# A change to a kernel

A Trainium2 kernel in raw Bass. Each change is traced through the code before it is run; then its result is given, and at the end why.

## The inputs

From the reference program:

~~~python
D_MODEL = 1024
BATCH = 1
SEQ = 512
DEPTH = 1
CHUNK = 64
Q_BLOCK = 128
FOX_HEADS = 8
FOX_HEAD_DIM = 64
FOX_WIDTH = FOX_HEADS * FOX_HEAD_DIM
DIFF_HEADS = 4
DIFF_HALF_DIM = 64
DIFF_HEAD_DIM = 2 * DIFF_HALF_DIM
DIFF_WIDTH = DIFF_HEADS * DIFF_HEAD_DIM
MIX_WIDTH = FOX_WIDTH + DIFF_WIDTH
IN_COLS = 3 * FOX_WIDTH + FOX_HEADS + 3 * DIFF_WIDTH
PEER_HEADS = 8
PEER_N_KEYS = 128
PEER_N_EXPERTS = PEER_N_KEYS * PEER_N_KEYS
PEER_HALF_DIM = 128
PEER_QUERY_DIM = 2 * PEER_HALF_DIM
PEER_TOPK = 16
PEER_TOKEN_BLOCK = 128
RMS_EPS = 1e-6
kernel_name = "hybrid_fox_diffattn_peer_block"
_drawn_inputs = setup_inputs
def setup_inputs(seed: int = 0) -> dict:
    key = jax.random.key(seed)
    ks = jax.random.split(key, 17)
    f32 = jnp.float32
    n = lambda k, shape, sc: jax.random.normal(k, shape, f32) * sc
    return {
        "x": n(ks[0], (BATCH, SEQ, D_MODEL), 1.0),
        "norm1_g": 1.0 + n(ks[1], (DEPTH, D_MODEL), 0.02),
        "w_in": n(ks[2], (DEPTH, D_MODEL, IN_COLS), D_MODEL ** -0.5),
        "b_f": 2.5 + n(ks[3], (DEPTH, FOX_HEADS), 0.5),
        "lambda_q1": n(ks[4], (DEPTH, DIFF_HALF_DIM), 0.1),
        "lambda_k1": n(ks[5], (DEPTH, DIFF_HALF_DIM), 0.1),
        "lambda_q2": n(ks[6], (DEPTH, DIFF_HALF_DIM), 0.1),
        "lambda_k2": n(ks[7], (DEPTH, DIFF_HALF_DIM), 0.1),
        "subln_g": 1.0 + n(ks[8], (DEPTH, DIFF_HEAD_DIM), 0.02),
        "w_out": n(ks[9], (DEPTH, MIX_WIDTH, D_MODEL), MIX_WIDTH ** -0.5),
        "norm2_g": 1.0 + n(ks[10], (DEPTH, D_MODEL), 0.02),
        "peer_w_q": n(ks[11], (DEPTH, D_MODEL, PEER_HEADS * PEER_QUERY_DIM), D_MODEL ** -0.5),
        "peer_sub_keys": n(ks[12], (DEPTH, PEER_HEADS, 2, PEER_N_KEYS, PEER_HALF_DIM), PEER_HALF_DIM ** -0.5),
        "peer_u": n(ks[13], (DEPTH, PEER_N_EXPERTS, D_MODEL), D_MODEL ** -0.5),
        "peer_v": n(ks[14], (DEPTH, PEER_N_EXPERTS, D_MODEL), 0.5),
        "final_g": 1.0 + n(ks[15], (D_MODEL,), 0.02),
    }
def setup_inputs(seed=0):
    import zlib
    import numpy as np
    out = dict(_drawn_inputs(seed))
    spreads = {}
    factors = {}
    for name, (base, spread) in spreads.items():
        noise = np.random.default_rng([zlib.crc32(name.encode()), seed]).standard_normal(out[name].shape)
        drawn = base * np.exp(spread * noise) if base else spread * noise
        out[name] = __import__('jax').numpy.asarray(drawn.astype(out[name].dtype))
    for name, factor in factors.items():
        out[name] = (out[name] * factor).astype(out[name].dtype)
    return out
~~~

## The kernel

This version passes the check below. Parts that the changes do not touch are left out, as marked.

~~~python
import math
from contextlib import ExitStack
import concourse.bass as bass
from concourse import mybir
F32 = mybir.dt.float32
I32 = mybir.dt.int32
U32 = mybir.dt.uint32
ALU = mybir.AluOpType
ACT = mybir.ActivationFunctionType
AX = mybir.AxisListType.X
P = 128
HALF_BANK = 256
BANK = 512
EPS = 1e-6
BIG = 1e30
HUGE = 3e38
LAMBDA_INIT = 0.8 - 0.6 * math.exp(-0.3 * 0)
GROUPS = [[0], [1, 2, 3]]
SEQ_TILES = 4
HOST_HEADS = 7
SHARE_ATTEND = [1.5, 2.2, 3.3, 4.4]
SHARE_ROWS = (3.6, 3.6)
SHARE_COLS = (1.0, 2.2)
EARLY_HEADS = 3
TURN_LAG, VALUES_LAG = 3, 4
JOINS = 3
COLS = 4
U_RING = 4
V_RING = 4
W_RING = 2
EARLY_PLACES = 6
EARLY_SLABS = 18
FORE_PLACES = 4
WARM_UPS = 12
S_RING = 6
LATE_HEADS = 4
LATE_EVERY = 5
BEHIND = 2
FOX = 512
def weight_slabs(w_in, w_out, peer_w_q, heads):
    def rows(a):
        return a.reshape(-1, P, a.shape[1]).transpose(1, 0, 2).reshape(P, -1)
    starts = [base + c for base in (0, FOX, 2 * FOX, 3 * FOX + heads, 4 * FOX + heads, 5 * FOX + heads)
              for c in range(0, FOX, HALF_BANK)]
    d = w_out.shape[0]
    return ([rows(w_in[:, c:c + HALF_BANK]) for c in starts]
            + [rows(w_out[r:r + BANK, c:c + BANK]) for r in range(0, d, BANK) for c in range(0, d, BANK)]
            + [rows(peer_w_q[:, c:c + HALF_BANK]) for c in range(0, peer_w_q.shape[1], HALF_BANK)]
            + [rows(w_in[:, 3 * FOX:3 * FOX + heads])])
def build(nc, x, x_cols, gain_cols, first_halves, slabs, f_cols, b_f, lambda_q1, lambda_k1, lambda_q2, lambda_k2, subln_g,
          norm2_g, sub_cols, peer_u, peer_v, peer_uv, final_g, out):
    _, SEQ, D = x.shape
    KC = D // P
    FH = b_f.shape[1]
    HD = lambda_q1.shape[1]
    DH = subln_g.shape[1]
    NDH = D // 2 // DH
    FW = FH * HD
    TILES = SEQ // P
    K1 = P
    PH = sub_cols.shape[1] // (2 * P)
    TOPK = 16
    SLAB = HALF_BANK
    CHUNK = 64
    slopes = [2.0 ** (-8.0 * (i + 1) / NDH) for i in range(NDH)]
    HEADS = TILES * PH
# ... lines 67 to 72 left out
    N_IN, N_OUT = len(in_kinds), (D // BANK) ** 2
    VALUE_SLABS = [s for s in range(len(in_kinds)) if in_kinds[s][0] == "vb"]
    ITEMS = FH + NDH
    MAPS = FH + 2 * NDH
    def maps_of(item):
        return [item] if item < FH else [FH + 2 * (item - FH), FH + 2 * (item - FH) + 1]
    def item_of(m):
        return m if m < FH else FH + (m - FH) // 2
    def items_of(half):
        return range(FH) if half == 0 else range(FH, ITEMS)
    def run_of(g, half):
        return [(t, it) for t in GROUPS[g] for it in items_of(half)]
    def steps_of(g, half):
        return len(run_of(g, half)) + VALUES_LAG
    def at_step(g, half, step):
        run = run_of(g, half)
        return run[step] if 0 <= step < len(run) else None
# ... lines 90 to 94 left out
    map_no = {tm: i for i, tm in enumerate(map_list)}
    def joined_no(t, item):
        return NDH * t + item - FH
    def parts_of(g, s):
        return list(range(len(GROUPS[g]))) if in_rows(g, s) else [0, 1]
    def turned(g, s):
        return len(GROUPS[g]) == 1 and in_kinds[s][0] not in ("va", "vb")
    def in_rows(g, s):
        return in_kinds[s][0] in ("va", "vb") or turned(g, s)
    def projections(g, lo, hi):
        ps = []
        for s in range(lo, hi):
            ps += [("project", g, s, q) for q in parts_of(g, s)]
            if s > 0 and turned(g, s - 1) and s > lo:
                ps += [("turn", g, s - 1)]
        assert not turned(g, hi - 1)
        return ps
# ... lines 112 to 126 left out
    def woven(a, b):
        def placed(ps):
            total, at, out = sum(share(p) for p in ps), 0.0, []
            for p in ps:
                at += share(p)
                out.append((at / total, p))
            return out
        return [p for _, p in sorted(placed(a) + placed(b), key=lambda x: x[0])]
# ... lines 135 to 145 left out
        def over(t, half):
            return len(items_of(half)) * (tiles.index(t) + 1) - 1 + VALUES_LAG
# ... lines 148 to 150 left out
            fox += [("selq", g, t + 1) for t in tiles[:-1] if s == FH * tiles.index(t) + 2]
# ... lines 152 to 189 left out
    GRP = TOPK // COLS
    SLOTS = HOST_HEADS * GRP
    GAPS = 2 * COLS + 1
# ... lines 193 to 195 left out
    AFTER = [[] for _ in range(SLOTS * GAPS)]
# ... lines 197 to 203 left out
    HOSTED_PIECES = BEFORE + [p for ps in AFTER for p in ps]
    g_late = len(GROUPS) - 1
    LATE_PE, LATE_ACT = {}, {}
    for e in range(LATE_HEADS):
        hd = PH - LATE_HEADS + e
        for step, p in ((0, ("query", g_late, 2 * hd)), (2, ("query", g_late, 2 * hd + 1)), (4, ("keys", g_late, hd))):
# ... lines 210 to 212 left out
    ORDER = HOSTED_PIECES + [LATE_PE[k] for k in sorted(LATE_PE)]
    MM = []
# ... lines 215 to 221 left out
        elif kind in ("forget", "lamrow", "query"):
# ... lines 223 to 242 left out
    MM_HOSTED = mm_no[("keys", PH - LATE_HEADS - 1, GROUPS[-1][-1])] + 1
# ... lines 244 to 248 left out
    def mm_done(name):
        return mm_no[name] + 1
    ON_SCALAR = ("factors", "project", "turn", "mixT", "hT", "query", "keys")
    with ExitStack() as ctx:
        def sb(name, shape, dt=F32):
            return ctx.enter_context(nc.sbuf_tensor(name, shape, dt))
        def sem(name):
            return ctx.enter_context(nc.semaphore(name))
# ... lines 257 to 261 left out
        store = sb("store", [P, PH * 2 * K1 + KC * max_n + KC * SEQ])
# ... lines 263 to 266 left out
        qT = store[:, q_at:k_at].rearrange("p (c n) -> p c n", c=KC)
        kv_t = store[:, k_at:k_at + KC * SEQ].rearrange("p (c n) -> p c n", c=KC)
# ... lines 269 to 279 left out
        mix_mem = sb("mix_mem", [P, 2 * D])
# ... lines 281 to 298 left out
        selq = mix_mem[:, D:D + FH * P].rearrange("p (a b n) -> p a b n", a=FH // 2, b=2)
        caug = sb("caug", [P, SEQ])
# ... lines 301 to 330 left out
        picked = sb("picked", [P, 2, TOPK])
        eidx = [sb(f"eidx{i}", [P, TOPK], I32) for i in range(3)]
        gneg = sb("gneg", [P, 1])
        gexp = sb("gexp", [P, 2, TOPK])
        gate_inv = sb("gate_inv", [P, 2])
        fin_inv = sb("fin_inv", [P, 1])
        gsum = sb("gsum", [P, 1])
        hid = sb("hid", [P, 2, TOPK])
        gel = sb("gel", [P, 2, TOPK])
        coef = sb("coef", [P, 2, TOPK])
        slab_mem = [m[:, k * KC * SLAB:(k + 1) * KC * SLAB]
                    for m in (w_ring[:, :, :, :].rearrange("p s c n -> p (s c n)"),
                              v_ring[:, :, :].rearrange("p a b -> p (a b)"),
                              u_ring[:, :, :].rearrange("p a b -> p (a b)")) for k in range(2)]
        assert len(slab_mem) == EARLY_PLACES
        slab_mem += [map_mem[:, k * KC * SLAB:(k + 1) * KC * SLAB] for k in range(2)]
        MAP_SLABS = [EARLY_SLABS + 2, EARLY_SLABS + 3]
        v_flat = v_all[:, :, :].rearrange("p a b -> p (a b)")
        w_flat = w_ring[:, :, :, :].rearrange("p s c n -> p (s c n)")
        ur_flat = u_ring[:, :, :].rearrange("p a b -> p (a b)")
        vr_flat = v_ring[:, :, :].rearrange("p a b -> p (a b)")
        def halves_of(m):
            return [m[:, k * 2 * D:(k + 1) * 2 * D] for k in range(2)]
        row_mem = [m for flat in (v_flat, map_mem) for m in halves_of(flat)]
        row_mem += [store[:, 0:PH * 2 * K1], mix_mem[:, :]]
        FREE_ROWS = len(row_mem)
        row_mem += [m for flat in (ur_flat, vr_flat) for m in halves_of(flat)]
        RING = len(row_mem)
        row_mem += [m for flat in (w_flat, act_mem) for m in halves_of(flat)]
        FULL_RING = len(row_mem)
        FULL_FROM = LATE_EVERY * LATE_HEADS * COLS + FULL_RING
        place_rows, places = {}, []
        for i in range((HEADS - HOST_HEADS) * TOPK):
            if i < FULL_FROM:
                place = i % RING
            elif i < FULL_FROM + FULL_RING - RING:
                place = RING + i - FULL_FROM
            else:
                place = places[i - FULL_RING]
            places.append(place)
            place_rows.setdefault(place, []).append(i)
        def bank(name):
            return ctx.enter_context(nc.psum_tensor(name, [P, BANK], F32))
        acc = [bank("acc0"), bank("acc1")]
        mm = [bank("mm0"), bank("mm1"), acc[0]]
        sc_b = [bank("sc0"), bank("sc1"), acc[1]]
        tr_b = bank("tr")
        o_b = bank("o")
        x_in = [sem(f"x_in{t}") for t in range(TILES)]
        consts_in = sem("consts_in")
        g1_in = sem("g1_in")
        xt_in = sem("xt_in")
# ... lines 383 to 397 left out
        mm_copied = sem("mm_copied")
# ... lines 399 to 404 left out
        selq_ready = sem("selq_ready")
        sc_full, sc_drained = sem("sc_full"), sem("sc_drained")
# ... lines 407 to 414 left out
        topk_step = sem("topk_step")
# ... lines 416 to 434 left out
        def bank_of(n):
            return (mm if n < MM_HOSTED else mm[0:2] + [sc_b[0]])[n % len(mm)]
        def emptied(name):
            scalar = name[0] in ON_SCALAR
            count = sum((u[0] in ON_SCALAR) == scalar for u in MM[:mm_no[name] + 1])
            return (mm_copied if scalar else mm_drained), count
        FORE_SLABS = slab_order.index((1, N_IN // 2 - 1)) + 1
# ... lines 442 to 449 left out
        def slab_place(n):
            earlier = [m for m in range(n) if slab_places[m] == slab_places[n]]
            return slab_places[n], earlier[-1] if earlier else -1
        def slab_count(n):
            return 1 + (slab_count(slab_place(n)[1]) if slab_place(n)[1] >= 0 else 0)
        def slab_view(n, sl):
            w = slab_mem[slab_place(n)[0]]
            if N_IN <= sl < N_IN + N_OUT:
                return w.rearrange("p (c n) -> p c n", n=BANK)
            return w.rearrange("p (c n) -> p c n", c=KC)
        HOSTED = HOST_HEADS * TOPK
        def row_place(n, c):
            i = TOPK * n + c - HOSTED
            return places[i], place_rows[places[i]].index(i) + 1
        def u_row(n, c):
            return row_mem[row_place(n, c)[0]][:, 0:D]
        def v_row(n, c):
            return row_mem[row_place(n, c)[0]][:, D:2 * D]
        def by_row(n, c):
            return GRP * n + GRP - 2 + c - (GRP - 2) * COLS + 1
        def group_at(k):
            return k // GRP, k // GRP % 2, k % GRP * COLS
        def pieces_in(n, grp, gap):
            return AFTER[(n * GRP + grp) * GAPS + gap]
        TK = 22
        TK_IDX = 21
        PARTS = 9
        UNITS = (TOPK << 8, 1 << 8)
        assert UNITS[1] >= K1
        FIN = 3
        assert PARTS == GAPS
        block = ctx.enter_context(nc.Block())
        @block.sync
        def _(sp):
            sp.dma_start(gain_c[:, :], gain_cols).then_inc(g1_in, 16)
            sp.dma_start(xs[:, :], x_cols[0]).then_inc(xt_in, 16)
            def load_slab(n):
                g, sl = slab_order[n]
                place, before = slab_place(n)
                if before >= 0:
                    sp.wait_ge(mm_full, slab_last_use[slab_order[before]] + 1)
                elif n in MAP_SLABS:
                    sp.wait_ge(pv_done, ITEMS)
                sp.dma_start(slab_mem[place], slabs[sl]).then_inc(slab_in[place], 16)
            mid = KC * SLAB // 2
            sp.dma_start(slab_mem[0][:, 0:mid], first_halves[0]).then_inc(first_slab, 16)
            sp.dma_start(slab_mem[0][:, mid:2 * mid], first_halves[1]).then_inc(slab_in[0], 16)
            load_slab(1)
            sp.dma_start(h[:, 0, :], x[0, 0:P, :]).then_inc(x_in[0], 16)
            for n in range(2, EARLY_PLACES - 1):
                load_slab(n)
# ... lines 501 to 532 left out
        def _(pool):
# ... lines 534 to 536 left out
            for side, unit in enumerate(UNITS):
                nc.gpsimd.iota(place_tags[:, side, :].bitcast(I32), pattern=[[unit, TOPK]], base=0, channel_multiplier=0).then_inc(pool_const, 1)
                nc.gpsimd.memset(place_bits[:, side, :].bitcast(I32), (TOPK - 1) * unit).then_inc(pool_const, 1)
            pool.wait_ge(pool_const, 7)
            nc.gpsimd.affine_select(out=ident[:, :], in_=ident[:, :], compare_op=ALU.not_equal, fill=1.0,
                                    base=0, pattern=[[-1, P]], channel_multiplier=1).then_inc(pool_const, 1)
            nc.gpsimd.affine_select(out=causal[:, SEQ - P:SEQ], in_=causal[:, SEQ - P:SEQ], compare_op=ALU.is_ge, fill=-BIG,
                                    base=0, pattern=[[-1, P]], channel_multiplier=1).then_inc(pool_const, 1)
            def gather_u(n, c):
                if n or c >= U_RING:
                    pool.wait_ge(dot_done, TOPK * n + c + 1 - U_RING)
                nc.gpsimd.indirect_dma_start(
                    out=u_ring[:, c % U_RING, :], out_offset=None, in_=peer_u[0],
                    in_offset=bass.IndirectOffsetOnAxis(ap=eidx[n % 3][:, c:c + 1], axis=0)).then_inc(u_in[c % U_RING], 16)
            def gather_v(n, c):
                if n or c >= V_RING:
                    pool.wait_ge(added, TOPK * n + c + 1 - V_RING)
                nc.gpsimd.indirect_dma_start(
                    out=v_ring[:, c % V_RING, :], out_offset=None, in_=peer_v[0],
                    in_offset=bass.IndirectOffsetOnAxis(ap=eidx[n % 3][:, c:c + 1], axis=0)).then_inc(v_in[c % V_RING], 16)
            def gather_row(n, c):
                place, lap = row_place(n, c)
                if lap > 1:
                    pool.wait_ge(v_used, place_rows[place][lap - 2] + 1)
                elif place == 0:
                    pool.wait_ge(pv_done, len(item_list))
                elif place == FREE_ROWS - 1:
                    pool.wait_ge(mm_full, mm_done(("mixT", TILES - 1, 1)))
                elif place == FREE_ROWS:
                    pool.wait_ge(dot_done, HOSTED)
                elif place == FREE_ROWS + 2:
                    pool.wait_ge(added, HOSTED)
                elif place == RING:
                    pool.wait_ge(mm_full, len(MM))
                nc.gpsimd.indirect_dma_start(
                    out=row_mem[place], out_offset=None, in_=peer_uv,
                    in_offset=bass.IndirectOffsetOnAxis(ap=eidx[n % 3][:, c:c + 1], axis=0)).then_inc(row_in[place], 16)
            def numbers_of(n):
                pool.wait_ge(topk_step, TK * n + TK_IDX)
            numbers_of(0)
            for c in range(COLS):
                if c == 2:
                    pool.wait_ge(mm_full, mm_done(("query", 0, 2)))
                gather_u(0, c)
            for n in range(HOST_HEADS):
                for c in range(TOPK):
                    ahead = TOPK * n + c + COLS
                    if ahead < HOSTED:
                        if ahead % TOPK == 0:
                            numbers_of(n + 1)
                        gather_u(ahead // TOPK, ahead % TOPK)
                    elif ahead - HOSTED < FREE_ROWS:
                        if ahead == HOSTED:
                            numbers_of(HOST_HEADS)
                        gather_row(HOST_HEADS, ahead - HOSTED)
                    if TOPK * n + c >= (BEHIND - 1) * COLS:
                        gather_v(*divmod(TOPK * n + c - (BEHIND - 1) * COLS, TOPK))
# ... lines 594 to 603 left out
        def _(pe):
            def mm_bank(name):
                n = mm_no[name]
                if n >= len(mm):
                    pe.wait_ge(*emptied(MM[n - len(mm)]))
                return bank_of(n)
            def transposes(name, src):
                b = mm_bank(name)
                for j in range(4):
                    last = nc.tensor.transpose(b[:, j * P:(j + 1) * P], src(j), ident[:, :])
                last.then_inc(mm_full, 1)
            def slab(g, sl):
                n = slab_order.index((g, sl))
                pe.wait_ge(slab_in[slab_place(n)[0]], 16 * slab_count(n))
                return slab_view(n, sl)
            def rows_out(name, j, w):
                bk = mm_bank(name)
                for c in range(KC):
                    if name[1:3] == (0, 0) and c % 4 == 0:
                        pe.wait_ge(xt_ready, c // 4 + 1)
                        if c:
                            pe.wait_ge(slab_in[0], 16)
                        else:
                            pe.wait_ge(first_slab, 16)
                    last = nc.tensor.matmul(bk[:, 0:SLAB], (qT if name[0] == "query" else actT)[:, c, j * P:(j + 1) * P], w[:, c, :],
                                            start=(c == 0), stop=(c == KC - 1))
                last.then_inc(mm_full, 1)
            def cols_out(name, n, w, q):
                bk = mm_bank(name)
                for c in range(KC):
                    last = nc.tensor.matmul(bk[:, 0:n], w[:, c, q * P:(q + 1) * P], actT[:, c, 0:n],
                                            start=(c == 0), stop=(c == KC - 1))
                last.then_inc(mm_full, 1)
            def first_query():
                w = slab(0, N_IN + N_OUT)
                bks = [mm_bank(("query", 0, c2)) for c2 in range(2)]
                for hf in range(2):
                    pe.wait_ge(*emptied(("hT", 0, hf)))
                    for c2 in range(2):
                        for c in range(4 * hf, 4 * hf + 4):
                            last = nc.tensor.matmul(bks[c2][:, 0:P], w[:, c, c2 * P:(c2 + 1) * P], qT[:, c, 0:P],
                                                    start=(c == 0), stop=(c == KC - 1))
                        if hf:
                            last.then_inc(mm_full, 1)
            def turn(name, at):
                bk = mm_bank(name)
                for q in range(2):
                    last = nc.tensor.transpose(bk[:, q * P:(q + 1) * P], staged[:, at, q * P:(q + 1) * P], ident[:, :])
                last.then_inc(mm_full, 1)
            def piece(kind, *p):
# ... lines 654 to 666 left out
                elif kind == "forget":
# ... lines 668 to 670 left out
                    if p[0] == 0:
# ... lines 672 to 674 left out
                        pe.wait_ge(*emptied(("forget", 0)))
                        nc.tensor.transpose(mm_bank(("fturn", 0))[0:FH, 0:P], f_rows[:, :], ident[:, :]).then_inc(mm_full, 1)
                        return
                    for c in range(KC):
                        last = nc.tensor.matmul(bk[0:FH, 0:n], wf[:, c, :], actT[:, c, 0:n], start=(c == 0), stop=(c == KC - 1))
                    last.then_inc(mm_full, 1)
                elif kind == "lamrow":
                    pe.wait_ge(dve_const, 1)
                    nc.tensor.matmul(mm_bank(("lamrow",))[:, 0:1], ones_row[:, :], lam_s[0:1, 4:5],
                                     start=True, stop=True).then_inc(mm_full, 1)
                elif kind == "attend":
                    attend(*p)
# ... lines 687 to 703 left out
                elif kind == "hT":
                    for hf in range(2):
                        pe.wait_ge(*emptied(("outproj", p[0], N_OUT - 2 + hf, p[1])))
                        transposes(("hT", p[1], hf), lambda j: h[:, p[1], (4 * hf + j) * P:(4 * hf + j + 1) * P])
                        if p[0] == 0 and hf == 0:
                            pe.wait_ge(factors_ready, later)
                            nc.tensor.matmul(mm_bank(("factors",))[:, 0:later * P], ones_block, factor_diag,
                                             start=True, stop=True).then_inc(mm_full, 1)
                elif kind == "query":
                    g, c2 = p
# ... lines 714 to 727 left out
                    if (g, hd) != (0, 0):
                        pe.wait_ge(*emptied(("query", g, 2 * hd + 1)))
                    pe.wait_ge(subk_in, 16)
                    for j, t in enumerate(GROUPS[g]):
                        bk = mm_bank(("keys", hd, t))
                        for sd in range(2):
                            if (g, hd) == (0, 0):
                                pe.wait_ge(*emptied(("query", 0, sd)))
                            c2 = 2 * hd + sd
                            last = nc.tensor.matmul(bk[:, sd * K1:(sd + 1) * K1], qyT[:, c2 % 3, j * P:(j + 1) * P], subkT[:, c2, :],
                                                    start=True, stop=True)
                        last.then_inc(mm_full, 1)
            def attend(g, half, step):
                if step == 0 and (g, half) == (0, 1):
                    pe.wait_ge(*emptied(("turn", 0, VALUE_SLABS[0] - 1)))
                elif step == 0:
                    pe.wait_ge(*emptied(("project", g, N_IN // 2 * (half + 1) - 1, len(GROUPS[g]) - 1)))
                if half == 0:
                    scores(g, half, step)
                    turned_map(g, half, step)
                else:
                    turned_map(g, half, step)
                    scores(g, half, step)
                values(g, half, step)
            def scores(g, half, step):
                if at_step(g, half, step):
                    t, it = at_step(g, half, step)
                    nk, j = P * (t + 1), GROUPS[g].index(t)
                    if it == 0:
                        pe.wait_ge(selq_ready, 2 * (t + 1))
                    for m in maps_of(it):
                        k = map_no[(t, m)]
                        if k >= len(sc_b):
                            pe.wait_ge(sc_drained, k + 1 - len(sc_b))
                        bk = sc_b[k % len(sc_b)]
                        if m < FH:
                            lo, ch = HD * (m % 2), m // 2
                        else:
                            lo, ch = HD * ((m - FH) % 2), KC // 2 + (m - FH) // 2
                        mo = nc.tensor.matmul(bk[:, 0:nk], qT[lo:lo + HD, ch, j * P:(j + 1) * P], kv_t[lo:lo + HD, ch, 0:nk],
                                              start=True, stop=(m >= FH))
                        if m < FH:
                            mo = nc.tensor.matmul(bk[:, 0:nk], selq[lo:lo + 40, m // 2, t % 2, :], caug[lo:lo + 40, 0:nk], start=False, stop=True)
                        mo.then_inc(sc_full, 1)
            def turned_map(g, half, step):
                if at_step(g, half, step - TURN_LAG):
                    t, it = at_step(g, half, step - TURN_LAG)
                    k = item_no[(t, it)]
                    if it < FH:
                        pe.wait_ge(exp_done, map_no[(t, it)] + 1)
                    else:
                        pe.wait_ge(comb_done, 2 * (NDH * t + it - FH + 1))
                    if k >= 1:
                        pe.wait_ge(tr_drained, k)
                    slot = map_no[(t, maps_of(it)[0])] % S_RING
                    for q in range(t + 1):
                        cols = slice(q * P, (q + 1) * P)
                        if it < FH:
                            last = nc.tensor.transpose(tr_b[:, cols], s_maps[:, slot, cols], ident[:, :])
                        else:
                            second = map_no[(t, maps_of(it)[1])] % S_RING
                            nc.tensor.matmul(tr_b[:, cols], s_maps[:, slot, cols], first_diag[:, joined_no(t, it) % JOINS, :],
                                             start=True, stop=False)
                            last = nc.tensor.matmul(tr_b[:, cols], s_maps[:, second, cols], diag[:, joined_no(t, it) % JOINS, :],
                                                    start=False, stop=True)
                    last.then_inc(tr_full, 1)
            def values(g, half, step):
                if at_step(g, half, step - VALUES_LAG):
                    t, it = at_step(g, half, step - VALUES_LAG)
                    k = item_no[(t, it)]
                    pe.wait_ge(tr_drained, k + 1)
                    if it == items_of(half)[0] and half_no[(t, half)] > 0:
                        pe.wait_ge(o_drained, half_no[(t, half)])
                    if g == 0 and it >= FH:
                        pe.wait_ge(*emptied(("project", 0, VALUE_SLABS[(it - FH) * DH // SLAB], 0)))
                    w = HD if it < FH else DH
                    col = HD * it if it < FH else DH * (it - FH)
                    vcol = col if it < FH else FW + col
                    for q in range(t + 1):
                        last = nc.tensor.matmul(o_b[:, col:col + w], pT[:, k % 2, q * P:(q + 1) * P], v_all[:, q, vcol:vcol + w],
                                                start=(q == 0), stop=(q == t))
                    last.then_inc(pv_done, 1)
            def peer_group(n, g0):
                for c in range(g0, g0 + COLS):
                    first = (n == HOST_HEADS or n % PH == 0) and c == 0
                    if first and n == HOST_HEADS:
                        pe.wait_ge(*emptied(MM[MM_HOSTED - 1]))
                        pe.wait_ge(*emptied(next(u for u in reversed(MM) if u[0] not in ON_SCALAR)))
                        pe.wait_ge(sc_drained, len(map_list))
                    elif first:
                        pe.wait_ge(acc_drained, 2 * (n // PH))
                    if first and n // PH == TILES - 1:
                        first = False
# ... lines 821 to 823 left out
                    place, lap = row_place(n, c)
                    pe.wait_ge(row_in[place], 16 * lap)
                    pe.wait_ge(diag_done, TOPK * n + c + 1 - HOSTED)
                    for half in range(2):
# ... lines 828 to 848 left out
        def _(act):
            asked = [0]
            given = [0]
            def mm_wait(name):
                act.wait_ge(mm_full, mm_done(name))
                return bank_of(mm_no[name])
            def four(b):
                return b[:, :].rearrange("p (c n) -> p c n", c=4)
            def root(dst, src, scale, count=None):
                asked[0] += 1
                given[0] += 1
                act.wait_ge(norm_ask, asked[0])
                nc.scalar.activation(dst, src, ACT.Sqrt, scale=scale, bias=eps[:, 0:1]).then_inc(act_norm, 1)
            def norm_rows(kind, t, st):
                nc.scalar.activation(xs[:, :] if t else hn[:, :], h[:, t, :], ACT.Square,
                                     accum_out=stat[:, st:st + 1]).then_inc(squared, 1)
                act.wait_ge(squared, squares[(kind, t)])
                nc.scalar.activation(stat[:, st + 1:st + 2], stat[:, st:st + 1], ACT.Sqrt, scale=1.0 / D,
                                     bias=eps[:, 0:1]).then_inc(act_norm, 1)
                given[0] += 1
            def query_scale(knd, ch):
                return HD ** -0.5 if knd == "qa" else -(HD ** -0.5) / slopes[ch - KC // 2]
            def piece(kind, *p):
# ... lines 872 to 891 left out
                elif kind == "project":
# ... lines 893 to 904 left out
                    else:
                        ch = col // P + q + (KC // 2 if knd in ("qb", "kb") else 0)
                        if knd in ("ka", "kb"):
                            t0 = GROUPS[g][0] * P
                            nc.scalar.activation(kv_t[:, ch, t0:t0 + n], bk[:, 0:n], ACT.Copy).then_inc(mm_copied, 1)
                        else:
                            nc.scalar.activation(qT[:, ch, 0:n], bk[:, 0:n], ACT.Copy, scale=query_scale(knd, ch)).then_inc(mm_copied, 1)
                elif kind == "turn":
                    g, sl = p
# ... lines 914 to 922 left out
                elif kind == "mixT":
# ... lines 924 to 926 left out
                    if hf == 0:
                        nc.scalar.activation(qT[:, 0:4, j * P:(j + 1) * P], four(bk), ACT.Copy).then_inc(mm_copied, 1)
                    else:
                        act.wait_ge(dve_const, 1)
                        nc.scalar.activation(qT[:, 4:8, j * P:(j + 1) * P], four(bk), ACT.Copy, scale=sub_c[:, 0:1]).then_inc(mm_copied, 1)
                elif kind == "hT":
                    g, t = p
# ... lines 934 to 989 left out
                elif kind == "selq" and p[0]:
                    g, t = p
                    act.wait_ge(c_ready, 2 * (g + 1))
                    if t > 1:
                        act.wait_ge(sc_full, map_no[(t - 2, FH - 1)] + 1)
                    for odd in range(2):
                        own = HD * odd + 32
                        for a in range(FH // 2):
                            last = nc.scalar.activation(selq[own:own + FH, a, t % 2, :], c_all[:, t * P:(t + 1) * P], ACT.Copy,
                                                        scale=ident[0:FH, 2 * a + odd:2 * a + odd + 1])
                        last.then_inc(selq_ready, 1)
                elif kind == "attend":
                    g, half, step = p
                    if at_step(g, half, step - TURN_LAG):
# ... lines 1004 to 1006 left out
                        if k >= 2:
                            act.wait_ge(pv_done, k - 1)
                        nc.scalar.activation(pT[:, k % 2, 0:nk], tr_b[:, 0:nk], ACT.Copy).then_inc(tr_drained, 1)
                    if at_step(g, half, step):
                        t, it = at_step(g, half, step)
                        for m in maps_of(it):
                            k = map_no[(t, m)]
                            act.wait_ge(sc_drained, k + 1)
                            s = s_maps[:, k % S_RING, 0:P * (t + 1)]
                            nc.scalar.activation(s, s, ACT.Exp, scale=-1.0, bias=negmax[t % 2][:, m:m + 1],
                                                 accum_out=rowsum[t % 2][:, m:m + 1]).then_inc(exp_done, 1)
                        if half == 1:
                            m1, m2 = maps_of(it)
                            k, sums = joined_no(t, it), rowsum[t % 2]
                            if k == 0:
                                act.wait_ge(lam_ready, 1)
                            act.wait_ge(exp_done, map_no[(t, m2)] + 1)
                            if k >= JOINS:
                                act.wait_ge(tr_full, item_no[((k - JOINS) // NDH, FH + (k - JOINS) % NDH)] + 1)
# ... lines 1026 to 1029 left out
            def gate_exp(n):
                act.wait_ge(topk_step, TK * n + TK_IDX)
                nc.scalar.activation(gneg[:, :], top_v[:, 0:1], ACT.Copy, scale=-1.0).then_inc(gneg_done, 1)
                if n > 1:
                    act.wait_ge(coef_done, GRP * (n - 1))
                act.wait_ge(gneg_done, n + 1)
                nc.scalar.activation(gexp[:, n % 2, :], top_v[:, :], ACT.Exp, bias=gneg[:, 0:1], accum_out=gsum[:, 0:1]).then_inc(gexp_done, 1)
            def gelu(n, par, g0):
                act.wait_ge(dot_done, TOPK * n + g0 + COLS)
                nc.scalar.activation(gel[:, par, g0:g0 + COLS], hid[:, par, g0:g0 + COLS], ACT.Gelu).then_inc(gelu_done, 1)
            def peer_group(n, par, g0):
                gelu(n, par, g0)
                act.wait_ge(coef_done, GRP * n + g0 // COLS + 1)
                for c in range(COLS):
                    if TOPK * n + g0 + c >= HOSTED + COLS:
                        act.wait_ge(v_used, TOPK * n + g0 + c + 1 - COLS - HOSTED)
                    nc.scalar.activation(diag[:, c, :], ident[:, :], ACT.Copy,
                                         scale=coef[:, par, g0 + c:g0 + c + 1]).then_inc(diag_done, 1)
            def peer_last(n, par, g0):
                for c in range(g0, g0 + COLS):
                    act.wait_ge(dot_done, TOPK * n + c + 1)
                    nc.scalar.activation(gel[:, par, c:c + 1], hid[:, par, c:c + 1], ACT.Gelu).then_inc(gelu_done, 1)
                    act.wait_ge(coef_done, by_row(n, c))
                    act.wait_ge(v_used, TOPK * n + c + 1 - COLS - HOSTED)
                    nc.scalar.activation(diag[:, c - g0, :], ident[:, :], ACT.Copy,
                                         scale=coef[:, par, c:c + 1]).then_inc(diag_done, 1)
            def fin_last(t):
                nc.scalar.activation(stat[:, 7:8], eps[:, :], ACT.Sqrt)
                act.wait_ge(v_used, PH * TOPK * TILES - HOSTED)
                for half in range(2):
                    if half:
                        act.wait_ge(last_made, 1)
                    nc.scalar.activation(xs[:, half * BANK:(half + 1) * BANK], acc[half][:, :], ACT.Square,
                                         accum_out=stat[:, 8 + half:9 + half]).then_inc(last_squared, 1)
                act.wait_ge(fin_step, FIN * t + 1)
                nc.scalar.activation(stat[:, 7:8], stat[:, 10:11], ACT.Sqrt, scale=1.0 / D, bias=eps[:, 0:1]).then_inc(fin_root, 1)
                act.wait_ge(fin_step, FIN * t + 2)
                nc.scalar.activation(fin[:, 0:BANK], fin[:, 0:BANK], ACT.Copy, scale=fin_inv[:, 0:1]).then_inc(last_scaled, 1)
            def fin_rt(t):
                act.wait_ge(fin_step, FIN * t + 1)
                nc.scalar.activation(stat[:, 7:8], stat[:, 6:7], ACT.Sqrt, scale=1.0 / D, bias=eps[:, 0:1]).then_inc(fin_root, 1)
# ... lines 1071 to 1102 left out
        def _(dve):
# ... lines 1104 to 1106 left out
            def link(ins):
                chain[0] += 1
                ins.then_inc(dve_chain, 1)
                dve.wait_ge(dve_chain, chain[0])
            def from_act(ins, steps=1):
                ins.then_inc(norm_ask, 1)
                rooted[0] += steps
                dve.wait_ge(act_norm, rooted[0])
            def mm_wait(name):
                dve.wait_ge(mm_full, mm_done(name))
                return bank_of(mm_no[name])
            def four(b):
                return b[:, :].rearrange("p (c n) -> p c n", c=4)
            def half_of(odd):
                return ident[0:FH, 0:FH].rearrange("p (a b) -> p a b", b=2)[:, :, odd]
            def norm_root():
                rooted[0] += 1
                dve.wait_ge(act_norm, rooted[0])
            def piece(kind, *p):
# ... lines 1126 to 1144 left out
                elif kind == "forget":
# ... lines 1146 to 1162 left out
                    for lo in (0, HD):
                        nc.vector.tensor_scalar(caug[lo:lo + FH, t0:t0 + n], c_all[:, t0:t0 + n], -1.0, None, ALU.mult).then_inc(c_ready, 1)
                    dve.wait_ge(c_ready, 2 * (g + 1))
                elif kind == "selq" and p[0] == 0:
                    g, t = p
                    if t > 1:
                        dve.wait_ge(sc_full, map_no[(t - 2, FH - 1)] + 1)
                    for odd in range(2):
                        own = HD * odd + 32
                        nc.vector.tensor_tensor(out=selq[own:own + FH, :, t % 2, :],
                                                in0=c_all[:, t * P:(t + 1) * P].unsqueeze(1).broadcast_to([FH, FH // 2, P]),
                                                in1=half_of(odd).unsqueeze(2).broadcast_to([FH, FH // 2, P]),
                                                op=ALU.mult).then_inc(selq_ready, 1)
                elif kind == "lambda":
                    link(nc.vector.tensor_tensor(out=lam_in[:, 0:2, :], in0=lam_in[:, 0:2, :], in1=lam_in[:, 2:4, :], op=ALU.mult))
# ... lines 1178 to 1188 left out
                elif kind == "mix":
                    g, t = p
                    dve.wait_ge(exp_done, map_no[(t, MAPS - 1)] + 1)
                    sums = rowsum[t % 2][:, FH:MAPS].rearrange("p (a b) -> p a b", b=2)
                    both, own = rinv[t % 2][:, FH:FH + NDH], rinv[t % 2][:, 0:NDH]
# ... lines 1194 to 1219 left out
                elif kind == "query" and p == (1, 1):
                    norm_root()
                    first, end = GROUPS[1][0], GROUPS[1][-1] + 1
                    nc.vector.reciprocal(rstd2[:, first:end], stat2[:, TILES + first:TILES + end]).then_inc(rstd2_ready, 1)
                    dve.wait_ge(rstd2_ready, 2)
            def attend(g, half, step):
                if at_step(g, half, step):
                    t, it = at_step(g, half, step)
                    nk = P * (t + 1)
                    for m in maps_of(it):
                        k = map_no[(t, m)]
                        dve.wait_ge(sc_full, k + 1)
                        if k >= S_RING:
                            t0, m0 = map_list[k - S_RING]
                            dve.wait_ge(tr_full, item_no[(t0, item_of(m0))] + 1)
                        strip, scale = (causal, -1.0) if m < FH else (dist, slopes[(m - FH) // 2])
                        nc.vector.tensor_tensor_reduce(out=s_maps[:, k % S_RING, 0:nk], in0=sc_b[k % len(sc_b)][:, 0:nk],
                                                       in1=strip[:, SEQ - nk:SEQ], scale=scale, scalar=HUGE,
                                                       op0=ALU.add, op1=ALU.min, accum_out=negmax[t % 2][:, m:m + 1]).then_inc(sc_drained, 1)
                if half == 0 and at_step(g, half, step - VALUES_LAG):
                    t, it = at_step(g, half, step - VALUES_LAG)
# ... lines 1241 to 1249 left out
            def after_topk(n, k):
                dve.wait_ge(topk_step, TK * n + k)
            def topk_first(n, par):
                dve.wait_ge(*emptied(("keys", n % PH, n // PH)))
                def after(k):
                    after_topk(n, k)
                s1 = [key_sc[:, n, 0:K1], key_sc[:, n, K1:2 * K1]]
                for q in range(2):
                    nc.vector.max(tk_v[:, q, 0:8], s1[q]).then_inc(topk_step, 1)
                for q in range(2):
                    after(q + 1)
                    nc.vector.match_replace(tk_w[:, q, :], tk_v[:, q, 0:8], s1[q], -HUGE).then_inc(topk_step, 1)
                for q in range(2):
                    nc.vector.max_index(tk_i[:, q, 0:8], tk_v[:, q, 0:8], s1[q]).then_inc(topk_step, 1)
                for q in range(2):
                    after(q + 3)
                    nc.vector.max(tk_v[:, q, 8:16], tk_w[:, q, :]).then_inc(topk_step, 1)
                for q in range(2):
                    after(q + 7)
                    nc.vector.max_index(tk_i[:, q, 8:16], tk_v[:, q, 8:16], tk_w[:, q, :]).then_inc(topk_step, 1)
                nc.vector.tensor_tensor(out=cand[:, :, :], in0=tk_v[:, 0, :].unsqueeze(2).broadcast_to([P, TOPK, TOPK]),
                                        in1=tk_v[:, 1, :].unsqueeze(1).broadcast_to([P, TOPK, TOPK]),
                                        op=ALU.add).then_inc(topk_step, 1)
            def topk_second(n, par, part):
                def after(k):
                    after_topk(n, k)
                cf = cand[:, :, :].rearrange("p a b -> p (a b)")
                wf_ = cand_w[:, :, :].rearrange("p a b -> p (a b)")
                if part == 0:
                    after(11)
                    nc.vector.max(top_v[:, 0:8], cf).then_inc(topk_step, 1)
                elif part == 1:
                    after(12)
                    nc.vector.match_replace(wf_, top_v[:, 0:8], cf, -HUGE).then_inc(topk_step, 1)
                    nc.vector.max_index(top_p[:, 0:8], top_v[:, 0:8], cf).then_inc(topk_step, 1)
                elif part == 2:
                    after(13)
                    nc.vector.max(top_v[:, 8:16], wf_).then_inc(topk_step, 1)
                elif part == 3:
                    after(15)
                    nc.vector.max_index(top_p[:, 8:16], top_v[:, 8:16], wf_).then_inc(topk_step, 1)
                elif part == 4:
                    nc.vector.tensor_tensor(out=tk_i[:, :, :], in0=tk_i[:, :, :], in1=place_tags[:, :, :], op=ALU.bitwise_or).then_inc(topk_step, 1)
# ... lines 1293 to 1313 left out
            def topk_gates(n, par):
                dve.wait_ge(gexp_done, n + 1)
                nc.vector.reciprocal(gate_inv[:, par:par + 1], gsum[:, :]).then_inc(topk_step, 1)
                after_topk(n, 22)
            def dot(n, par, c):
                dve.wait_ge(u_in[c % U_RING], 16 * (TOPK // U_RING) * n + 16 * (c // U_RING + 1))
                nc.vector.tensor_tensor_reduce(out=u_ring[:, c % U_RING, :], in0=u_ring[:, c % U_RING, :], in1=hn[:, :],
                                               scale=1.0, scalar=0.0, op0=ALU.mult, op1=ALU.add,
                                               accum_out=hid[:, par, c:c + 1]).then_inc(dot_done, 1)
            def row_dot(n, par, c):
                place, lap = row_place(n, c)
                dve.wait_ge(row_in[place], 16 * lap)
                nc.vector.tensor_tensor_reduce(out=u_row(n, c), in0=u_row(n, c), in1=hn[:, :],
                                               scale=1.0, scalar=0.0, op0=ALU.mult, op1=ALU.add,
                                               accum_out=hid[:, par, c:c + 1]).then_inc(dot_done, 1)
            def last_rows(n, par, g0):
                for c in range(g0, g0 + COLS):
                    place, lap = row_place(n, c)
                    dve.wait_ge(row_in[place], 16 * lap)
                    nc.vector.tensor_tensor_reduce(out=u_row(n, c), in0=u_row(n, c), in1=hn[:, :],
                                                   scale=1.0, scalar=0.0, op0=ALU.mult, op1=ALU.add,
                                                   accum_out=hid[:, par, c:c + 1]).then_inc(dot_done, 1)
                    dve.wait_ge(gelu_done, by_row(n, c))
                    nc.vector.scalar_tensor_tensor(out=coef[:, par, c:c + 1], in0=gel[:, par, c:c + 1], scalar=gate_inv[:, par:par + 1],
                                                   in1=gexp[:, par, c:c + 1], op0=ALU.mult, op1=ALU.mult).then_inc(coef_done, 1)
            def coefs(n, par, g0):
                dve.wait_ge(gelu_done, GRP * n + g0 // COLS + 1)
                nc.vector.scalar_tensor_tensor(out=coef[:, par, g0:g0 + COLS], in0=gel[:, par, g0:g0 + COLS], scalar=gate_inv[:, par:par + 1],
                                               in1=gexp[:, par, g0:g0 + COLS], op0=ALU.mult, op1=ALU.mult).then_inc(coef_done, 1)
            def add_row(n, par, c):
                dve.wait_ge(v_in[c % V_RING], 16 * (TOPK // V_RING) * n + 16 * (c // V_RING + 1))
                dve.wait_ge(coef_done, GRP * n + c // COLS + 1)
                if n or c:
                    dve.wait_ge(added, TOPK * n + c)
                ht = h[:, n // PH, :]
                nc.vector.scalar_tensor_tensor(out=ht, in0=v_ring[:, c % V_RING, :], scalar=coef[:, par, c:c + 1], in1=ht,
                                               op0=ALU.mult, op1=ALU.add).then_inc(added, 1)
            def hn_tile(t):
                ht = h[:, t, :] if isinstance(t, int) else h[:, bass.ds(t, 1), :].rearrange("p a n -> p (a n)")
                rt = rstd2[:, t:t + 1] if isinstance(t, int) else rstd2[:, bass.ds(t, 1)]
                nc.vector.scalar_tensor_tensor(out=hn[:, :], in0=ht, scalar=rt, in1=g2b[:, :], op0=ALU.mult, op1=ALU.mult).then_inc(hn_ready, 1)
                dve.wait_ge(hn_ready, t + 1)
# ... lines 1356 to 1414 left out
            def topk_all(n, par):
                topk_first(n, par)
                for part in range(PARTS):
                    topk_second(n, par, part)
            def next_head(n, par, grp):
                if grp == 0:
                    if n == 0:
                        topk_gates(n, par)
                    topk_first(n + 1, 1 - par)
                elif grp == 1:
                    for part in range(PARTS):
                        topk_second(n + 1, 1 - par, part)
                elif grp == 3:
                    topk_gates(n + 1, 1 - par)
            def later_cols():
                dve.wait_ge(cols_in, 16 * later)
                dve.wait_ge(*emptied(("factors",)))
                rows = factor_rows.rearrange("p (t n) -> p t n", t=later)
                for c in range(KC):
                    nc.vector.scalar_tensor_tensor(out=actT[:, c, :].rearrange("p (t n) -> p t n", t=later),
                                                   in0=v_all[:, 1:TILES, c * P:(c + 1) * P], scalar=g1c[:, c:c + 1], in1=rows,
                                                   op0=ALU.mult, op1=ALU.mult).then_inc(cols_ready, 1)
# ... lines 1437 to 1497 left out
_TABLES = ('peer_u', 'peer_v')
_INS = ['x', 'x_cols', 'gain_cols', 'first_halves', 'slabs', 'f_cols', 'b_f', 'lambda_q1', 'lambda_k1', 'lambda_q2', 'lambda_k2', 'subln_g',
        'norm2_g', 'sub_cols', 'peer_u', 'peer_v', 'peer_uv', 'final_g']
def kernel(**inputs):
# ... lines 1502 to 1516 left out
    for name in _INS:
        a = _np.ascontiguousarray(given[name])
        arrays[f"in_{name}_dram"] = a
        args.append(nc.dram_tensor(f"in_{name}_dram", a.shape, _mybir.dt.from_np(a.dtype), kind="ExternalInput").ap())
    shape = inputs['x'].shape
    args.append(nc.dram_tensor("out_0_dram", shape, _mybir.dt.from_np(_np.dtype('float32')), kind="ExternalOutput").ap())
# ... lines 1523 to 1526 left out
~~~

## The check

Each version is built for the chip and then run in the instruction-level simulator with its race detector on. The run must end, and the outputs must be finite and agree with the reference within bounds. A version can fail by a data race, a semaphore race, a deadlock, NaN or inf, wrong values, a read of memory that it has not written, or a refusal by the build. The simulator fills memory that was never written with NaN and refuses most reads of bytes that still belong to an earlier tile.

## Change 1, to the kernel above

~~~diff
--- before.py
+++ after.py
@@ -17,7 +17,7 @@
 LAMBDA_INIT = 0.8 - 0.6 * math.exp(-0.3 * 0)
 GROUPS = [[0], [1, 2, 3]]
 SEQ_TILES = 4
-HOST_HEADS = 7
+HOST_HEADS = 6
 SHARE_ATTEND = [1.5, 2.2, 3.3, 4.4]
 SHARE_ROWS = (3.6, 3.6)
 SHARE_COLS = (1.0, 2.2)
@@ -749,26 +749,34 @@
                     turned_map(g, half, step)
                     scores(g, half, step)
                 values(g, half, step)
+            def pair_scores(g, step):
+                t, first = at_step(g, 0, step)
+                nk, j = P * (t + 1), GROUPS[g].index(t)
+                if first == 0:
+                    pe.wait_ge(selq_ready, 2 * (t + 1))
+                both = [(HD * (m % 2), m // 2, map_no[(t, m)]) for m in (first, first + 1)]
+                for lo, ch, k in both:
+                    if k >= len(sc_b):
+                        pe.wait_ge(sc_drained, k + 1 - len(sc_b))
+                    nc.tensor.matmul(sc_b[k % len(sc_b)][:, 0:nk], qT[lo:lo + HD, ch, j * P:(j + 1) * P], kv_t[lo:lo + HD, ch, 0:nk],
+                                     start=True, stop=False)
+                for lo, ch, k in both:
+                    nc.tensor.matmul(sc_b[k % len(sc_b)][:, 0:nk], selq[lo:lo + 40, ch, t % 2, :], caug[lo:lo + 40, 0:nk],
+                                     start=False, stop=True).then_inc(sc_full, 1)
             def scores(g, half, step):
-                if at_step(g, half, step):
+                if half == 0:
+                    if step % 2 == 0 and at_step(g, half, step):
+                        pair_scores(g, step)
+                elif at_step(g, half, step):
                     t, it = at_step(g, half, step)
                     nk, j = P * (t + 1), GROUPS[g].index(t)
-                    if it == 0:
-                        pe.wait_ge(selq_ready, 2 * (t + 1))
                     for m in maps_of(it):
                         k = map_no[(t, m)]
                         if k >= len(sc_b):
                             pe.wait_ge(sc_drained, k + 1 - len(sc_b))
-                        bk = sc_b[k % len(sc_b)]
-                        if m < FH:
-                            lo, ch = HD * (m % 2), m // 2
-                        else:
-                            lo, ch = HD * ((m - FH) % 2), KC // 2 + (m - FH) // 2
-                        mo = nc.tensor.matmul(bk[:, 0:nk], qT[lo:lo + HD, ch, j * P:(j + 1) * P], kv_t[lo:lo + HD, ch, 0:nk],
-                                              start=True, stop=(m >= FH))
-                        if m < FH:
-                            mo = nc.tensor.matmul(bk[:, 0:nk], selq[lo:lo + 40, m // 2, t % 2, :], caug[lo:lo + 40, 0:nk], start=False, stop=True)
-                        mo.then_inc(sc_full, 1)
+                        lo, ch = HD * ((m - FH) % 2), KC // 2 + (m - FH) // 2
+                        nc.tensor.matmul(sc_b[k % len(sc_b)][:, 0:nk], qT[lo:lo + HD, ch, j * P:(j + 1) * P], kv_t[lo:lo + HD, ch, 0:nk],
+                                         start=True, stop=True).then_inc(sc_full, 1)
             def turned_map(g, half, step):
                 if at_step(g, half, step - TURN_LAG):
                     t, it = at_step(g, half, step - TURN_LAG)
~~~

### Trace

1. The diff, hunk by hunk.
 - `HOST_HEADS` 7 -> 6. This touches `SLOTS`, the `AFTER` list, `HOSTED`, `places`/`place_rows`, `row_in` laps, `v_used` counts, and the head at which `peer_group` first writes `acc`.
 - New `pair_scores(g, step)`: banks `sc_b[k % 3]`, operands `qT`, `kv_t`, `selq`, `caug`, semaphores `selq_ready`, `sc_drained`, `sc_full`.
 - `scores`: half 0 calls the pair on even steps only. Half 1 keeps the differential maps, one matmul each.

2. Coverage of the pairs. `FH` = 8, so `run_of(0, 0)` has 8 entries and `run_of(1, 0)` has 24. Even steps 0, 2, 4, 6 give `first` = 0, 2, 4, 6 and heads (0,1)..(6,7). In group 1, step 8 gives t = 2 with `first` 0, and step 22 gives t = 3 with heads (6,7). No pair crosses a tile, because 8 is even. Steps 8..11 of group 0 are flush steps where `at_step` returns None. Every fox map is issued exactly once.

3. Operands. For m = 1 the old code had lo = 64, ch = 0 and selq index `m // 2` = 0. The new tuple is (64, 0, k) and `selq[..., ch, ...]` uses 0. For m = 7 it is (64, 3), as before. `kv_t` and `selq` start at partitions 0 or 64 on both sides. The half 1 formula is the old else branch, and `stop=True` equals `m >= FH` there.

4. Does the interleaving spoil accumulation? The order for k = 0, 1 is: start into bank 0, start into bank 1, add into bank 0, add into bank 1. The Trainium skill's PSUM page says a first matmul clears bits only in its own 2 KiB bank. k and k+1 modulo 3 always differ, so opening map k+1 leaves map k's bits set. The later add therefore accumulates on map k.

5. Do two row tiles collide in one bank? Even heads use rows from 0 and odd heads rows from 64, and that page forbids different row tiles in one bank at the same time. Within a pair the banks differ. Between pairs, map 3 (rows from 64) returns to bank 0, used by map 0 (rows from 0). It first waits `sc_drained >= 1`, which follows the DVE's read of map 0. That read waited `sc_full >= 1`, which comes from map 0's closing matmul. The reuse is ordered.

6. Semaphore counts. The closing matmuls increment `sc_full` in order k, k+1, and matmuls complete in program order by the tensor engine page. `sc_full >= k+1` therefore means map k is closed. No `sc_full` increment occurs on an opening matmul. The DVE reads bank k only after its closing matmul.

7. Does issuing head s+1 at step s deadlock?
 - For step 0, k = 0 and 1 take no wait.
 - For step 2, k = 2 takes none and k = 3 needs `sc_drained >= 1`, met from step 0.
 - For step 6, k = 7 needs 5 drained, so map 4. Map 4 is below `S_RING`, so it needs no `tr_full`.
 - In a middle pair at relative step s, map s+1 needs map s-2 drained. That drain waits for the turned item s-8, which PE turned at step s-5.
 - Turning at step s needs exp of map s-3, already issued.
 All these dependencies point back in PE order. After a half ends, its flush steps have turned all of its items, so a differential map reused at a fox start is no obstacle either. The list lines that build `map_list` are left out; consecutive fox maps in run order are what the unchanged DVE and PE loops use.

8. Is `selq`/`caug` data present for the earlier head? The pair at `first == 0` waits `selq_ready >= 2*(t+1)`. The two increments per tile cover both odd halves, hence head 1 too. In the reverse direction, the writer of tile t waits `sc_full >= map_no[(t-2, 7)] + 1`. That is the closing matmul of head 7, the last reader of that slot. For t = 3 the writer is tied to step 10, while head 7 of t = 1 is issued at step 6. No cycle appears. `qT` and `kv_t` are covered at step 0 by `emptied(("project", ...))` for the whole half.

9. `HOST_HEADS` = 6: `HOSTED` = 96, and row heads are 6..31, giving 416 rows. The rings stay: `FREE_ROWS` 6, `RING` 10, `FULL_RING` 14, `FULL_FROM` = 80 + 14 = 94. Rows 94..97 get places 10..13 and row 98 copies `places[84]` = 4. The preceding rows 84..93 hold 4..9, 0..3, so the ring has period 14 with all places distinct. A second lap waits `v_used` of the earlier row. The last row index is 415, inside `places`.

10. Pool order near the end of hosting. Trip 92 has `ahead` = 96: it waits for head 6's indices, then `gather_row(6, 0)` waits `pv_done` for all items, then `gather_v` for 88. Could DVE need row 88 before attention ends? The gather lag is one group and adds run `BEHIND` = 2 groups late, so group 22 should be added beyond slot 23, while the hosted pieces sit in slots up to 23. The margin is the same distance from the end as with 7 heads. Trip 95 issues row 3; later rows are in a left-out part.

11. Memory released to row places. Place 0 waits for all values matmuls, place 5 for `mixT` of the last tile, place 6 for `dot_done >= 96`, place 8 for `added >= 96`, and place 10 for all of `MM`. Places 1 to 4 follow place 0 in the Pool queue. Each condition is a function of `HOSTED` or of a named piece, none of the literal 7. The `store` layout is partly left out, but its place is gated after attention as before.

12. The new row head 6 of tile 0. `peer_group` has `first` at n = 6, c = 0, waiting for the last hosted MM, the last DVE-drained one, and all `sc_drained`. That frees `acc[0]` and `acc[1]`, which double as `mm[2]` and `sc_b[2]`. Heads 6 and 7 accumulate together; n = 8 is the next first and waits `acc_drained >= 2`. Rows of heads 0..5 go to `h[:, 0, :]` through `add_row`. ACT's `v_used` waits subtract `HOSTED`, starting at row 100 with a count of 1. The rest of `peer_group` and `fin_tile` is left out.

13. Are keys ready in time? `topk_first(7)` now belongs to head 6, after hosting. Head 8 needs `keys` (0, tile 1) during head 6; hosted pieces include it, since only the last `LATE_HEADS` = 4 heads of group 1 are late. Late head 4 is first needed for n = 12, prepared from n = 10 on. From group 24, twenty late groups end at group 44, the start of n = 11, with head 4 first. That is earlier than before relative to use.

14. Parity and index rings. `par` changes with n for head 6 (0 instead of 1 for 7), and `eidx[n % 3]` follows n. The driving loop is in left-out lines; the printed helpers take n and par as arguments. `by_row(31, 8)` = 124 + 2 + 0 + 1 = 127, independent of hosting. The placing of pieces in `AFTER`, now 24 * 9 = 216 gaps instead of 252, is left out, so a hidden fixed slot cannot be excluded.

15. Weighing. No printed line yields a fault. The riskiest new access is the opening matmul of map k+1 while map k is still open. It is closed by `sc_b[k % len(sc_b)]` putting them in distinct banks, and by `pe.wait_ge(sc_drained, k + 1 - len(sc_b))` before reuse. The residual risk is the unprinted scheduling for six hosted heads. The forecast is that the version passes.

Verdict before the run: it passes the check (chance of passing: 82 in 100).

### Result

The version failed with a data race.

~~~text
RaceCondition: Single-core race (core 0)
READ(store) without proper synchronization with prior op WRITE(store) that updates row_in4 to 16, but this READ only waited on row_in4 >= 0. The prior op is SDMA packets on SWDGE queue 0 (qPoolDynamic) engines 0,1,2,3,4,5,6,7,8,9,10,11,12,13,14,15 (#192 on engine 0).
Prior Instruction I-956 :  PL DMACopy out=[dt.float32@store_set:[[9216, 128], [1, 2048]]] in=[dt.float32@in_peer_uv_dram_set:[[2048, 16384], [1, 2048]], dt.int32@eidx0_set+4:[[16, 128], [1, 1]], R[Pool_last_index_954]] queue=qPoolDynamic mode=Copy oob_is_err=True cce_op=AluOpType.bypass single_packet=False ant_dge_precooked=False  update:S[row_in4]+=16
Current Instruction I-9482 : DVE Max wait:S[mm_copied]>=49 out=[dt.float32@tk_v_set:[[32, 128], [1, 8]]] in=[dt.float32@store_set+1792:[[9216, 128], [1, 128]]]  update:S[topk_step]++1
~~~

## Trying a fix

The message pairs a gather into place 4, `store[:, 0:PH * 2 * K1]`, of row (6, 4) (`eidx0`, offset 4, `row_in4`) with the first `Max` of `topk_first(7)`: `store` offset 1792 is 7 * 256, head 7's scores. `gather_row` gives place 4 no wait of its own; it inherits `numbers_of(6)`. With `HOST_HEADS = 7` the inherited wait was `numbers_of(7)`, behind the last tile 0 read. `HOST_HEADS = 6` leaves head 7 unread. A repair must hold this place until head 7's six readers of `s1` finish: `topk_step` at `TK * 7 + 6`. Holding it as row 4 may deadlock: the last four `gather_v` calls likely follow it in Pool order, and the DVE likely needs them before `topk_first(7)`. So `store` moves behind the `u_ring` and `v_ring` places, as place 9, where `added >= HOSTED` has already passed. The other first laps keep their waits.

~~~diff
--- before.py
+++ after.py
@@ -353,7 +353,8 @@
             return [m[:, k * 2 * D:(k + 1) * 2 * D] for k in range(2)]
         row_mem = [m for flat in (v_flat, map_mem) for m in halves_of(flat)]
-        row_mem += [store[:, 0:PH * 2 * K1], mix_mem[:, :]]
+        row_mem += [mix_mem[:, :]]
         FREE_ROWS = len(row_mem)
         row_mem += [m for flat in (ur_flat, vr_flat) for m in halves_of(flat)]
+        row_mem += [store[:, 0:PH * 2 * K1]]
         RING = len(row_mem)
         row_mem += [m for flat in (w_flat, act_mem) for m in halves_of(flat)]
@@ -567,4 +568,6 @@
                 elif place == FREE_ROWS + 2:
                     pool.wait_ge(added, HOSTED)
+                elif place == RING - 1:
+                    pool.wait_ge(topk_step, TK * (PH - 1) + 6)
                 elif place == RING:
                     pool.wait_ge(mm_full, len(MM))
~~~

Row 9 now takes `store` after both max, both match_replace and the first two max_index instructions of head 7. `topk_first(7)` belongs to group 0 of head 6 and row 9 to group 2, so the wait should be met. `RING` stays 10, while `FREE_ROWS` falls to 5 and brings the `dot_done` and `added` waits one row earlier. If unprinted Pool lines assume six free rows, that may deadlock; another fault of six hosted heads may also show. Chance of passing: 64 in 100.

The patched version passed the check.

The run confirms that the ordered reuse of `store` passes with six hosted heads and the paired scores; it was not made on a chip. The patch cures the fault. It gives up one of six free rows: `dot_done` and `added` gate one row earlier, and `store` is first filled as row 9. That the wait would deadlock at row 4 was a guess at left-out lines, which no run tested. No other place to mend shows.

## Why change 1 failed

The rule is that a DMA may overwrite bytes that another engine reads only after a semaphore shows that their last reader is done. It comes from the message and the code's own waits. Before the change the first row waited for `topk_step` 175, past head 7's last read of `key_sc` at 160; with six hosted heads it waits for 153. On a chip the engines synchronise only through semaphores (the Trainium skill's architecture page), so head 7 could rank gathered expert rows as scores.

The trace in hindsight. Step 11 went wrong: "The `store` layout is partly left out, but its place is gated after attention as before." It took attention for the last user of that memory and never asked which heads' scores were still unread. The size `PH * 2 * K1` in both `store` and the row place, beside the read of `key_sc[:, n, K1:2*K1]`, points to the alias.

That the waits in `gather_row` hold "none of the literal 7" is true but settles nothing: the index wait ahead of them, `numbers_of(HOST_HEADS)`, covered `store` only while `HOST_HEADS` was at least `PH - 1`, the last head of tile 0. Step 13 wrote "`topk_first(7)` now belongs to head 6, after hosting", which is the late reader itself, but tested only whether the keys were ready, not whether they were still intact. Step 15 named the interleaved pair as the riskiest access. The patched version leaves those matmuls alone and passes.

To carry over. When a change moves a reuse of memory earlier or its last reader later, list for every reused place its last readers and check that some wait ahead of the overwrite still covers each of them. A wait on the indices may have been covering an unrelated buffer only because of the old constant.
